# A change to a kernel

A Trainium2 kernel in Tile. Each change is traced through the code before it is run; then its result is given, and at the end why.

## The inputs

From the reference program:

~~~python
D_MODEL = 1024
BATCH = 1
SEQ = 256
DEPTH = 1
SB_HEADS = 8
SB_HEAD_DIM = 64
SB_WIDTH = SB_HEADS * SB_HEAD_DIM
SB_BLOCK = 128
GLA_HEADS = 4
GLA_DK = 64
GLA_DV = 128
GLA_KW = GLA_HEADS * GLA_DK
GLA_VW = GLA_HEADS * GLA_DV
GLA_RANK = 16
GLA_TAU = 16.0
GLA_CHUNK = 64
D_FF = 2816
CONV_WIDTH = 3
EPS = 1e-6
IN_SIZES = (SB_WIDTH, SB_WIDTH, SB_WIDTH,
            GLA_KW, GLA_KW, GLA_VW, GLA_VW,
            GLA_RANK,
            D_MODEL, D_MODEL)
IN_TOTAL = sum(IN_SIZES)
D_POOL = D_MODEL // 2
POOL_WINDOWS = (2, 4, 8, 16)
N_POOL_GROUPS = len(POOL_WINDOWS)
POOL_GROUP_DIM = D_POOL // N_POOL_GROUPS
V_HEAD_DIM = 64
N_HEADS = (D_MODEL // 2) // V_HEAD_DIM
D_ATTN = N_HEADS * V_HEAD_DIM
D_MIX = D_POOL + D_ATTN
QK_NOPE_DIM = 64
QK_ROPE_DIM = 32
QK_DIM = QK_NOPE_DIM + QK_ROPE_DIM
Q_LORA_RANK = D_MODEL // 4
KV_LORA_RANK = D_MODEL // 8
ROPE_THETA = 10000.0
Q_BLOCK = 128
D_IN_PROJ = D_POOL + Q_LORA_RANK + KV_LORA_RANK + QK_ROPE_DIM
N_EXPERTS = 32
def setup_inputs(seed=0):
    out = dict(first_inputs(seed))
    for name, value in second_inputs(seed + 1).items():
        if name != "x":
            out[name + "_2"] = value
    return out
def setup_inputs(seed=0):
    import zlib
    import numpy as np
    out = dict(_drawn_inputs(seed))
    spreads = {}
    factors = {'b_gate': 2.955, 'conv_b': 3.005, 'b_gate_up_2': 8.0, 'b_down_2': 8.0, 'b_router_2': 3.091}
    for name, (base, spread) in spreads.items():
        noise = np.random.default_rng([zlib.crc32(name.encode()), seed]).standard_normal(out[name].shape)
        drawn = base * np.exp(spread * noise) if base else spread * noise
        out[name] = __import__('jax').numpy.asarray(drawn.astype(out[name].dtype))
    for name, factor in factors.items():
        out[name] = (out[name] * factor).astype(out[name].dtype)
    return out
~~~

## The kernel

This version passes the check below. Parts that the changes do not touch are left out, as marked.

~~~python
from contextlib import ExitStack
import numpy as np
import concourse.bass as bass
import concourse.tile as tile
from concourse import mybir
F32 = mybir.dt.float32
F32R = mybir.dt.float32r
BF16 = mybir.dt.bfloat16
I32 = mybir.dt.int32
U32 = mybir.dt.uint32
AF = mybir.ActivationFunctionType
OP = mybir.AluOpType
AX = mybir.AxisListType
PSUM = bass.MemoryType.PSUM
PE = mybir.EngineType.PE
P = 128
T = 256
D = 1024
DC = 8
NF = 22
NE = 32
CAP = 64
EPS = 1e-6
NEG = -1.0e30
RING_A = 3
RING_B = 2
RING_C = 6
RING = RING_A + RING_B + RING_C
QSCALE = 96.0 ** -0.5
ALPHA = 1.702
LIMIT = 7.0
VEC = {}
# ... lines 33 to 38 left out
NVEC = _n
CST = {}
# ... lines 41 to 45 left out
NCST = _n
# ... lines 47 to 52 left out
TWO_PI = 6.283185307179586
MAGIC = 12582912.0
PI_LO = 3.1415925
TWO_PI_PARTS = (6.28125, 0.0019350051879882812, 3.0199159795074593e-07)
W_IN_ORDER = (("gqk", 1536), ("gv", 2048), ("sbq", 0), ("sbk", 512), ("sbv", 1024), ("gr", 2560),
# ... lines 58 to 61 left out
    def put(name, v):
        a, b = CST[name]
        c[:, a:b] = v
    put("suf", np.where(i[:, None] >= i[None, :], -1.0, 0.0))
    same = (i[:, None] // 64) == (i[None, :] // 64)
# ... lines 67 to 141 left out
def build(nc, tc, a, out, dump=lambda name, ap: None, upto=99):
    ctx = ExitStack()
    mm = nc.tensor.matmul
    act = nc.scalar.activation
    vtt = nc.vector.tensor_tensor
    vts = nc.vector.tensor_scalar
    stt = nc.vector.scalar_tensor_tensor
    with ctx:
        enter = ctx.enter_context
        enter(tc.manual_schedule(engines={PE, mybir.EngineType.SP}))
        cp = enter(tc.tile_pool(name="cp", bufs=1))
        ring = [enter(tc.tile_pool(name="ra", bufs=RING_A))] * RING_A
        aux = enter(tc.tile_pool(name="aux", bufs=4, space=PSUM))
        front = ExitStack()
        fenter = front.enter_context
        mmp = fenter(tc.tile_pool(name="mm", bufs=4, space=PSUM))
        hl = fenter(tc.tile_pool(name="hl", side="right", bufs=3))
        fc = fenter(tc.tile_pool(name="fc", side="right", bufs=1))
        rs = fenter(tc.tile_pool(name="rs", side="right", bufs=1))
        phase = ExitStack()
        ctx.push(phase)
        def table(name, after=None):
            phase.close()
            with tc.issue_after(after.ins) if after else ExitStack():
                pre = tc.keep_in_program_order(nc.scalar.preload_act_table_set(name))
            phase.enter_context(tc.issue_after(pre.ins if hasattr(pre, "ins") else pre))
        LNEXP = "natural_log_exp_and_others"
        table(LNEXP)
        def load(pool, name, shape, ap, rows=P):
            t = pool.tile(shape, F32, name=name)
            nc.sync.dma_start(out=t if rows == P else t[0:rows, :], in_=ap)
            return t
        def ring_tile():
            ring.append(ring.pop(0))
            return ring[-1].tile([P, 4096], F32, name="w")
        def wload(ap, n=4096):
            t = ring_tile()
            nc.sync.dma_start(out=t[:, :n], in_=ap)
            return t
        def eload(i):
            t = ring_tile()
            cuts = (0, 4096) if i < 6 * NE - 4 else (0, 2048, 4096) if i < 6 * NE - 1 else (0, 2048, 3072, 4096)
            for p, q in zip(cuts, cuts[1:]):
                nc.sync.dma_start(out=t[:, p:q], in_=a["wexp"][i // 6, i % 6, :, p:q])
            return t
        def bank(pool, name):
            return pool.tile([P, 512], F32, name=name)
        xs = ExitStack()
        xp = xs.enter_context(tc.tile_pool(name="xp", side="right", bufs=1))
        xT = xp.tile([P, DC, T], F32, name="xT")
# ... lines 192 to 200 left out
        def vec(name, j=0, n=1):
            s = VEC[name][0]
            return vecs[:, s + j:s + j + n]
        def const(name):
            s, e = CST[name]
            return cst[:, s:e]
        def const2(name):
            s, e = CS2[name]
            return cst2[:, s:e]
        ident = const2("ident")
        ones = cp.tile([P, P], F32, name="ones")
        nc.vector.memset(ones, 1.0)
        nones = fc.tile([P, P], F32, name="nones")
        nc.vector.memset(nones, -1.0)
        def rstd(ps, n, name, y=None):
            u = rs.tile([P, T], F32, name="rs_u")
            l = rs.tile([P, T], F32, name="rs_l")
            if y is None:
                y = rs.tile([P, T], F32, name=name)
# ... lines 220 to 227 left out
        def split(src, n, name="", pool=None):
            shape = [P, n]
            hi = (pool or hl).tile(shape, F32R, name=name + "hi")
            lo = (pool or hl).tile(shape, F32R, name=name + "lo")
            act(hi, src, AF.Copy)
            vtt(lo, src, hi[:].bitcast(F32), op=OP.subtract)
            return hi, lo
        def split3(src, k, n):
            hi = hl.tile([P, 1024], F32R, name="hi")
            lo = hl.tile([P, 1024], F32R, name="lo")
            hv = hi[:].rearrange("p (k n) -> p k n", k=k)
            lv = lo[:].rearrange("p (k n) -> p k n", k=k)
            act(hv, src, AF.Copy)
            vtt(lv, src, hv.bitcast(F32), op=OP.subtract)
            return hv, lv
        def unit_b(ps, hv, lv, xh, xl, nk, start=True, stop=True):
            for k in range(nk):
                mm(ps, hv[:, k, :], xh[:, k, :], start=start and k == 0, stop=False, skip_group_check=True)
                mm(ps, hv[:, k, :], xl[:, k, :], start=False, stop=False, skip_group_check=True)
            for k in range(nk):
                mm(ps, lv[:, k, :], xh[:, k, :], start=False, stop=stop and k == nk - 1, skip_group_check=True)
# ... lines 249 to 279 left out
        def run(gen):
            for _ in gen:
                pass
        def fill(gens, n):
            for _ in range(n):
                while gens:
                    try:
                        next(gens[0])
                        break
                    except StopIteration:
                        gens.pop(0)
        def colsum(sq, nk, ps, start=True, stop=True):
            for k in range(nk):
                mm(ps, ones, sq[:, k, :], start=start and k == 0, stop=stop and k == nk - 1, skip_group_check=True)
        sq = xp.tile([P, DC, T], F32, name="sq")
        xh = xp.tile([P, DC, T], F32R, name="xh")
        xl = xp.tile([P, DC, T], F32R, name="xl")
# ... lines 297 to 304 left out
        ap1 = ats.enter_context(tc.tile_pool(name="ap1", side="right", bufs=1))
        tp = ats.enter_context(tc.tile_pool(name="tp", side="right", bufs=2))
# ... lines 307 to 309 left out
        def s2():
            return ap1.tile([P, 512], F32, name="s2", bufs=3)
        wt = {}
        for j, (name, _) in enumerate(W_IN_ORDER):
            wt[name] = (lambda j=j: wload(a["win"][j].rearrange("p k n -> p (k n)")))
        gqk = ap1.tile([P, 4, T], F32, name="gqk")
        gq, gk = gqk[:, 0:2, :], gqk[:, 2:4, :]
        vv = ap1.tile([P, 4, 512], F32, name="vv")
        gv, sbv = vv[:, 0:2, :], vv[:, 2:4, :]
        qk = ap1.tile([P, 8, T], F32, name="qk")
        sbq, sbk = qk[:, 0:4, :], qk[:, 4:8, :]
        gr = ap1.tile([P, 4, T], F32, name="gr")
        gates = ap1.tile([P, 16, T], F32, name="gates")
        r0 = rs.tile([P, T], F32, name="r0")
        rcol = fc.tile([P, 2], F32, name="rcol")
        r0b = r0[:].unsqueeze(1).to_broadcast([P, 2, T])
        def ev_cols(dst, scale=None):
            def f(j, ps):
                o, i = dst[:, 2 * j:2 * j + 2, :], ps[:].rearrange("p (a t) -> p a t", a=2)
                if scale is None:
                    vtt(o, i, r0b, op=OP.mult)
                else:
                    stt(o, i, scale, r0b, op0=OP.mult, op1=OP.mult)
            return f
        def ev_gqk(j, ps):
            ev_cols((gq, gk)[j], (0.125, None)[j])(0, ps)
        def ev_rows(dst):
            def f(tt, ps):
                act(dst[:, tt, :], ps, AF.Copy, scale=rcol[:, tt:tt + 1])
            return f
        def later(f):
            yield from f()
# ... lines 342 to 349 left out
        wgs = tuple(ap1.tile([P, DC, 16], F32R, name=n) for n in ("wgh", "wgl"))
# ... lines 351 to 354 left out
        gaT = ap1.tile([16, T], F32, name="gaT")
        vtt(gaT, gaps[:16, :T], r0[0:16, :], op=OP.mult)
        rps = bank(aux, "aux")
        for tt in range(2):
# ... lines 359 to 373 left out
        for tt in range(2):
# ... lines 375 to 378 left out
        ls = ap1.tile([P, 2, 256], F32, name="ls")
        act(t1, aps, AF.Abs)
        act(t1, t1, AF.Exp, scale=-1.0)
# ... lines 382 to 390 left out
        cums = ap1.tile([P, 2, 4, 64], F32, name="ls")
# ... lines 392 to 394 left out
        qdki = ap1.tile([P, 4, T], F32, name="qdki")
        qd, ki = qdki[:, 0:2, :], qdki[:, 2:4, :]
        ke = ap1.tile([P, 2, T], F32, name="ke")
        fl = lambda t: (t if isinstance(t, bass.AP) else t[:]).rearrange("p k t -> p (k t)")
        dec = ap1.tile([P, 2, 4], F32, name="dec")
        act(e1, cumf, AF.Exp)
        vtt(fl(qd), fl(gq), e1, op=OP.mult)
        e2 = s2()
        act(e2, cumf, AF.Exp, scale=-1.0)
        vtt(fl(ki), fl(gk), e2, op=OP.mult)
# ... lines 405 to 409 left out
        vtt(fl(ke), fl(gk), e3, op=OP.mult)
        fill(fillers, 2)
        gm = ap1.tile([P, 1, 128], I32, name="gm")
        nc.vector.tensor_copy(gm[:, 0, :], const("glamask"))
        attT = ap1.tile([P, 2, 4, 128], F32, name="attT")
        nc.gpsimd.memset(attT, 0.0)
        kps = bank(aux, "aux")
        for tt in range(2):
# ... lines 418 to 428 left out
        ket = ap1.tile([P, 2, 2, 128], F32, name="ls")
# ... lines 430 to 445 left out
        S = ap1.tile([P, 3, 2, 128], F32, name="S")
# ... lines 447 to 452 left out
        og = [bank(aux, "aux") for _ in range(2)]
# ... lines 454 to 465 left out
        og_s = ap1.tile([P, 2, 2, T], F32, name="gqk")
        gsq = ap1.tile([P, 2, 512], F32, name="attT")
# ... lines 468 to 475 left out
        gl = ap1.tile([P, 2, 512], F32, name="qdki")
# ... lines 477 to 479 left out
        act(gl, gl, AF.Exp, scale=-0.5)
        vtt(gl[:].rearrange("p a b -> p (a b)"), gl[:].rearrange("p a b -> p (a b)"),
            og_s[:].rearrange("p a b t -> p (a b t)"), op=OP.mult)
        bmask = ap1.tile([P, 128], BF16, name="bmask")
        nc.vector.tensor_copy(bmask, const("sbmask"))
        bid = fc.tile([P, 128], BF16, name="bid")
        nc.vector.tensor_copy(bid, ident)
        sh = ap1.tile([P, 4, T], F32R, name="sh")
        sl = ap1.tile([P, 4, T], F32R, name="sl")
        fill(fillers, 5)
        def sb_z(h):
# ... lines 491 to 498 left out
            l = tp.tile([P, 512], F32, name="t1")[:, :384]
            sp = tp.tile([P, 512], F32, name="t2")[:, :384]
# ... lines 501 to 505 left out
        def sb_c(z, sp):
            suf = const("suf")
            mm(z[:, 0:256], suf, sp[:, 0:256], start=False, stop=False, skip_group_check=True)
            mm(z[:, 128:256], nones, sp[:, 256:384], start=False, stop=False, skip_group_check=True)
            mm(z[:, 256:384], suf, sp[:, 256:384], start=False, stop=True, skip_group_check=True)
            w = tp.tile([P, 512], F32, name="t3")[:, :384]
            act(w, z[:, :384], AF.Exp)
            return w
        def sb_o(h, w, ops):
            o = ops[(h % 2) * 64:(h % 2) * 64 + 64, 0:256]
            mm(o, sbv[:, 0, h * 64:(h + 1) * 64], w[:, 0:256], start=True, stop=False, skip_group_check=True)
            mm(o[:, 128:256], sbv[:, 1, h * 64:(h + 1) * 64], w[:, 256:384], start=False, stop=True,
               skip_group_check=True)
        def sb():
            for p in range(4):
                zz = [sb_z(2 * p + i) for i in range(2)]
                yield
                ww = [sb_c(*v) for v in zz]
                yield
                o = bank(mmp, "mm")
                for i in range(2):
                    sb_o(2 * p + i, ww[i], o)
                act(sh[:, p, :], o[:, :T], AF.Copy)
                vtt(sl[:, p, :], o[:, :T], sh[:, p, :].bitcast(F32), op=OP.subtract)
                yield
# ... lines 531 to 535 left out
        for i, _ in enumerate(sb()):
# ... lines 537 to 541 left out
        posi = ap1.tile([P, T], I32, name="posi")
        nc.gpsimd.dma_start(out=posi, in_=a["pos"].to_broadcast([P, T]))
        rope = const("rope")
        cs = fc.tile([P, T], F32, name="cs")
# ... lines 546 to 560 left out
        bg2 = fc.tile([P, 16], F32, name="bg2")
        vts(bg2, vec("b_gate", 0, 16), 0.5, None, op0=OP.mult)
        ghl = xp.tile([P, DC, T], F32R, name="sq")
# ... lines 564 to 576 left out
        yh = ap1.tile([P, DC, T], F32R, name="vv")
        yl = ap1.tile([P, DC, T], F32R, name="qk")
        wv = [w[:].rearrange("p (k n) -> p k n", k=4) for w in wb]
        for c2 in range(4):
# ... lines 581 to 588 left out
            ya = tp.tile([P, 512], F32, name="t1")
            yb = tp.tile([P, 512], F32, name="t2")
# ... lines 591 to 597 left out
        fh = xp.tile([P, DC, T], F32R, name="xh")
        flo = xp.tile([P, DC, T], F32R, name="xl")
        fg = xp.tile([P, DC, T], F32, name="sq")
# ... lines 601 to 603 left out
        def ev_out(t0):
            def f(j, ps):
# ... lines 606 to 610 left out
                q = tp.tile([P, 2, T], F32, name="t3")
# ... lines 612 to 621 left out
        def ffn_split(w, i):
            v = w[:].rearrange("p (k n) -> p k n", k=DC)
            return zip(*[split3(v[:, :, (2 * i + s) * 128:(2 * i + s + 1) * 128], DC, 128) for s in range(2)])
# ... lines 625 to 631 left out
        ring.extend([enter(tc.tile_pool(name="rb", side="left", bufs=RING_B))] * RING_B)
        tp = xs.enter_context(tc.tile_pool(name="fp", side="right", bufs=2))
        table("gelu_apprx_tanh_and_others")
        acc = [bank(aux, "aux") for _ in range(4)]
        apad = [tp.tile([P, T + 2], F32, name="apad%d" % i, bufs=1) for i in range(2)]
# ... lines 637 to 639 left out
        def ffn_pair(j, hv, lv):
# ... lines 641 to 645 left out
            g = tp.tile([P, T], F32, name="ffg")
            vtt(g, ps[:, T:2 * T], rf, op=OP.mult)
            b = tp.tile([P, T], F32, name="ffb")
# ... lines 649 to 653 left out
            hi = tp.tile([P, T], F32R, name="ffh", bufs=4)
            lo = tp.tile([P, T], F32R, name="ffl", bufs=4)
# ... lines 656 to 658 left out
        def ffn_out(k, hv, lv, cs=range(8), first=False, last=False):
            hi, lo = actq[k]
            for c in cs:
                o = acc[c // 2][:, (c % 2) * T:(c % 2 + 1) * T]
                w1 = hv[:, c * 128:(c + 1) * 128]
                w2 = lv[:, c * 128:(c + 1) * 128]
                mm(o, w1, hi, start=first and c % 2 == 0, stop=False, skip_group_check=True)
                mm(o, w1, lo, start=False, stop=False, skip_group_check=True)
                mm(o, w2, hi, start=False, stop=last, skip_group_check=True)
# ... lines 668 to 692 left out
        bX = enter(tc.tile_pool(name="bX", side="left", bufs=1))
        bx = ExitStack()
        b2x = bx.enter_context(tc.tile_pool(name="b2x", side="left", bufs=1))
        X = bX.tile([P, DC, T], F32, name="X")
        vh = b2x.tile([P, DC, T], F32R, name="vh")
        vl = b2x.tile([P, DC, T], F32R, name="vl")
        gfa = fc.tile([P, DC], F32, name="gfa")
# ... lines 700 to 708 left out
        for c2 in range(4):
            q = tp.tile([P, 2, 2, T], F32, name="nsq", bufs=2)
# ... lines 711 to 714 left out
            for i in range(2):
                q_ = tp.tile([P, T], F32, name=("ffh", "ffl")[i], bufs=4)
                vtt(q_, q[:, i, 0, :], q[:, i, 1, :], op=OP.add)
                sums.append(q_)
        y12 = b2x.tile([P, 2, T], F32, name="y12")
        r1, r12 = y12[:, 0, :], y12[:, 1, :]
        r12b = r12.unsqueeze(1).to_broadcast([P, 2, T])
        def norms():
# ... lines 723 to 726 left out
            u12 = tp.tile([P, 2, T], F32, name="u12", bufs=1)
            l12 = tp.tile([P, 2, T], F32, name="l12", bufs=1)
# ... lines 729 to 741 left out
        def ev_qkv(j, ps):
            if j == 0:
                vtt(qkv["qkl"][:, 0:2, :], ps[:].rearrange("p (a t) -> p a t", a=2), r12b, op=OP.mult)
            else:
                vtt(qkv["qkl"][:, 2, :], ps[:, 0:T], r12, op=OP.mult)
                vtt(qkv["kr"], ps[0:64, T:2 * T], r12[0:64, :], op=OP.mult)
# ... lines 748 to 751 left out
        b2 = front.enter_context(tc.tile_pool(name="b2", side="right", bufs=1))
# ... lines 753 to 759 left out
        wexp = [eload(i) for i in range(RING_A + RING_B - 2)]
        qkl = qkv["qkl"] = b2.tile([P, 3, T], F32, name="qkl")
        kr = qkv["kr"] = b2.tile([64, T], F32, name="kr")
        run(head)
        upad = b2.tile([P, 4, T + 16], F32, name="pa")
        nc.gpsimd.memset(upad[:, :, 0:16], 0.0)
        def ev_u(j, ps):
            vtt(upad[:, 2 * j:2 * j + 2, 16:], ps[:].rearrange("p (a t) -> p a t", a=2), r12b, op=OP.mult)
        ufill = [tile_b(w2s[1], DC, vh, vl, ev_u)]
        fill(ufill, 2)
        q2 = b2.tile([P, 3, T], F32, name="diff")
# ... lines 771 to 774 left out
        ra = b2.tile([P, 2, T], F32, name="pt", bufs=2)
        rb = b2.tile([P, 2, T], F32, name="pt", bufs=2)
# ... lines 777 to 779 left out
        act(rb, rb, AF.Exp, scale=-0.5)
# ... lines 781 to 790 left out
        ps = bank(mmp, "mm")
        mm(ps[64:128, 0:T], const("ksel")[0:64, :], kr, start=True, stop=True)
        krd = b2.tile([P, T], F32, name="krd")
        nc.vector.tensor_copy(krd[64:128, :], ps[64:128, 0:T])
        fill(ufill, 9)
        q4 = b2x.tile([P, 8, T], F32, name="vh")
        k4 = b2x.tile([P, 8, T], F32, name="vl")
        for i in range(2):
            nc.vector.tensor_copy(k4[64:128, 4 * i:4 * i + 4, :], krd[64:128, :].unsqueeze(1).to_broadcast([64, 4, T]))
        V = b2.tile([P, 2, 512], F32, name="V")
# ... lines 801 to 818 left out
        for tt in range(2):
# ... lines 820 to 822 left out
        sA = b2.tile([P, 4, T + 16], F32, name="pb")
        sB = b2.tile([P, 4, T + 16], F32, name="pc")
        W = T + 16
# ... lines 826 to 830 left out
        tmp = b2.tile([P, 4, 16], F32, name="ptmp")
        diff = b2.tile([P, 4, T], F32, name="diff")
        yp = b2.tile([P, 4, T], F32, name="pc")
# ... lines 834 to 839 left out
        q3 = b2.tile([P, 4, T], F32, name="pb")
        mh = b2.tile([P, DC, T], F32R, name="wq")
        ml = b2.tile([P, DC, T], F32R, name="ml")
# ... lines 843 to 864 left out
        bmla = b2.tile([P, 128], BF16, name="bmla")
        nc.vector.tensor_copy(bmla, const("mlamask"))
        def mla_s(h):
# ... lines 868 to 872 left out
            mx = b2.tile([P, 2], F32, name="mx", bufs=3)
# ... lines 874 to 876 left out
            pr = b2.tile([P, 384], F32, name="pr", bufs=3)
            sm = b2.tile([P, 2], F32, name="sm", bufs=3)
# ... lines 879 to 884 left out
        def mla_t(pr):
            ps = bank(mmp, "mm")
            for i in range(3):
                nc.tensor.transpose(ps[:, i * 128:(i + 1) * 128], pr[:, i * 128:(i + 1) * 128], ident)
            pt = b2.tile([P, 384], F32, name="pt", bufs=2)
            nc.scalar.copy(pt, ps[:, 0:384])
            return pt
        def mla_o(p, pts):
            ops = bank(mmp, "mm")
            for st_ in range(2):
                for i in range(2):
                    h = 2 * p + i
                    o = ops[i * 64:i * 64 + 64, 128 * st_:256]
                    mm(o, V[:, st_, h * 64:(h + 1) * 64], pts[i][:, 256 * st_:256 + 128 * st_], start=st_ == 0,
                       stop=st_ == 1, skip_group_check=True)
            act(q3[:, p, :], ops[:, 0:T], AF.Square)
            act(mh[:, 4 + p, :], ops[:, 0:T], AF.Copy, scale=vec("out_attn", p))
            stt(ml[:, 4 + p, :], ops[:, 0:T], vec("out_attn", p), mh[:, 4 + p, :].bitcast(F32),
                op0=OP.mult, op1=OP.subtract)
# ... lines 904 to 918 left out
        def out_part(half, ys, first):
            for k in range(4):
                kc = 4 * half + k
                hi, lo = split(wo2[half][:, k * 1024:(k + 1) * 1024], 1024)
                for tt in range(2):
                    s_ = slice(tt * 128, (tt + 1) * 128)
                    for nh in range(2):
                        n_ = slice(nh * 512, (nh + 1) * 512)
                        for part in range(3):
                            mm(ys[tt][nh], (mh, ml, mh)[part][:, kc, s_], (hi, hi, lo)[part][:, n_],
                               start=first and k == 0 and part == 0, stop=k == 3 and part == 2, skip_group_check=True)
                    yield
        def residual():
            for tt in range(2):
                for c in range(DC):
                    mm(yb[tt][c // 4][:, (c % 4) * 128:(c % 4 + 1) * 128], X[:, c, tt * 128:(tt + 1) * 128], ident,
                       start=c % 4 == 0, stop=False, skip_group_check=True)
                yield
        pm_ = pool_mix()
        hd = heads()
        res = residual()
        outp = [out_part(0, yb, False)]
        next(pm_)
        for step, _ in enumerate(hd):
# ... lines 943 to 947 left out
            if prs_done[0] and len(wexp) < RING_A + RING_B + 1:
                bx.close()
                ring[:0] = [enter(tc.tile_pool(name="rc", side="left", bufs=1))]
# ... lines 951 to 955 left out
        x2m = bX.tile([P, 2, D], F32, name="X")
        x2 = x2m
        for tt in range(2):
# ... lines 959 to 962 left out
        for _ in range(3):
            next(op1)
        sta = bank(mmp, "mm")
        for tt in range(2):
# ... lines 967 to 969 left out
        rt_ = b2.tile([P, 2], F32, name="rt_")
        vts(rt_, sta[:, 0:2], 1.0 / 512, EPS, op0=OP.mult, op1=OP.add)
        act(rt_, rt_, AF.Ln)
        act(rt_, rt_, AF.Exp, scale=-0.5)
        for tt in range(2):
# ... lines 975 to 979 left out
        ring[:0] = [enter(tc.tile_pool(name="rd", side="left", bufs=RING_C - 1))] * (RING_C - 1)
        mo = enter(tc.tile_pool(name="mo", side="right", bufs=1))
        rt = ExitStack()
        rp = rt.enter_context(tc.tile_pool(name="rp", side="right", bufs=1))
        pm = rt.enter_context(tc.tile_pool(name="pm", bufs=4, space=PSUM))
# ... lines 985 to 987 left out
        def token_rstd(name, src, junk):
            ss = mo.tile([P, 2, 2], F32, name="ss")
# ... lines 990 to 992 left out
            u = mo.tile([P, 2], F32, name="tr_u")
            l = mo.tile([P, 2], F32, name="tr_l")
            r = mo.tile([P, 2], F32, name=name)
# ... lines 996 to 1004 left out
        hT = rp.tile([P, 2, DC, 128], F32, name="hT")
        lps = bank(pm, "pm")
        for tt in range(2):
# ... lines 1008 to 1014 left out
        for tt in range(2):
# ... lines 1016 to 1018 left out
        for tt in range(2):
            for nh in range(2):
                mm(y[tt][nh], ident, x2m[:, tt, nh * 512:(nh + 1) * 512], start=True, stop=False, skip_group_check=True)
        rm = token_rstd("rm", lambda tt, nh: x2m[:, tt, nh * 512:(nh + 1) * 512],
                        rp.tile([P, 512], F32, name="junk"))
        lg = rp.tile([P, 2, NE], F32, name="lg")
        for tt in range(2):
            stt(lg[:, tt, :], lps[:, tt * NE:(tt + 1) * NE], rm[:, tt:tt + 1], br, op0=OP.mult, op1=OP.add)
        dump("lg", lg)
        mx = rp.tile([P, 2, 8], F32, name="rmx")
        ix = rp.tile([P, 2, 8], U32, name="rix")
        ixf = rp.tile([P, 2, 4], F32, name="rixf")
        g4 = rp.tile([P, 2, 4], F32, name="g4")
        gs = rp.tile([P, 2], F32, name="gs")
        for tt in range(2):
            nc.vector.max(mx[:, tt, :], lg[:, tt, :])
            nc.vector.max_index(ix[:, tt, :], mx[:, tt, :], lg[:, tt, :])
            vts(g4[:, tt, :], mx[:, tt, 0:4], mx[:, tt, 0:1], None, op0=OP.subtract)
            act(g4[:, tt, :], g4[:, tt, :], AF.Exp, accum_out=gs[:, tt:tt + 1])
        nc.vector.reciprocal(gs, gs)
        nc.vector.tensor_copy(ixf, ix[:, :, 0:4])
        vtt(g4, g4, gs[:].unsqueeze(2).to_broadcast([P, 2, 4]), op=OP.mult)
        oh = rp.tile([P, 8, NE], F32, name="roh")
        og = rp.tile([P, 8, NE], F32, name="rog")
        flat8 = lambda t: t[:].rearrange("p a b -> p (a b)").unsqueeze(2).to_broadcast([P, 8, NE])
        vtt(oh, const2("iota32").unsqueeze(1).to_broadcast([P, 8, NE]), flat8(ixf), op=OP.is_equal)
        vtt(og, oh, flat8(g4), op=OP.mult)
        M = rp.tile([P, 2, NE], F32, name="M")
        G = mo.tile([P, 2, NE], F32, name="G")
        nc.vector.tensor_reduce(M, oh[:].rearrange("p (t k) e -> p t e k", t=2), axis=AX.X, op=OP.add)
        nc.vector.tensor_reduce(G, og[:].rearrange("p (t k) e -> p t e k", t=2), axis=AX.X, op=OP.add)
        ps = bank(pm, "pm")
        uex = const2("uex")
# ... lines 1052 to 1056 left out
        pos = mo.tile([P, 2, NE], F32, name="pos1")
        stt(pos[:].rearrange("p a e -> p (a e)"), ps[:, 0:64], 1.0, M[:].rearrange("p a e -> p (a e)"),
            op0=OP.add, op1=OP.mult)
        cf = mo.tile([1, 3, NE], F32, name="cf")
        over = mo.tile([1, 7], F32, name="over")
        word = mo.tile([1, 7], I32, name="word")
        for b in range(3):
            stt(cf[:, b, :], ps[0:1, 64:96], float((b + 1) * CAP), const2("pow2")[0:1, :], op0=OP.is_gt, op1=OP.mult)
        nc.vector.tensor_reduce(over[:, 0:6], cf[:].rearrange("p b (h e) -> p (b h) e", h=2), axis=AX.X, op=OP.add)
        vtt(over[:, 6:7], over[:, 0:1], over[:, 1:2], op=OP.add)
        nc.vector.tensor_copy(word, over)
        rt.close()
        wk = enter(tc.tile_pool(name="wk", side="right", bufs=1))
        pgu = enter(tc.tile_pool(name="pgu", bufs=1, space=PSUM))
        pg = enter(tc.tile_pool(name="pg", bufs=2, space=PSUM))
        iota = const2("iota")
        def onehots(es, scale, name, block=0, t=None):
            if t is None:
                t = wk.tile([P, 2, len(es) * CAP], F32, name=name)
            for i, e in enumerate(es):
                for tt in range(2):
                    nc.gpsimd.tensor_scalar(t[:, tt, i * CAP:(i + 1) * CAP], iota[:, block * CAP:(block + 1) * CAP],
                                            pos[:, tt, e:e + 1], scale(e, tt), op0=OP.is_equal, op1=OP.mult)
            return t
        def rcol(e, tt):
            return rm[:, tt:tt + 1]
        def gcol(e, tt):
            return G[:, tt, e:e + 1]
        def gather(xg, oh, n, part):
            per = 512 // n
            ps = bank(pg, "tr")
            for j in range(per):
                for tt in range(2):
                    c = part * per + j
                    mm(ps[:, j * n:(j + 1) * n], x2m[:, tt, c * 128:(c + 1) * 128], oh[:, tt, :], start=tt == 0,
                       stop=tt == 1)
            cs_ = slice(part * per, (part + 1) * per)
            vtt(xg[:, cs_, :], ps[:].rearrange("p (a b) -> p a b", a=per),
                gf2[:, cs_].unsqueeze(2).to_broadcast([P, per, n]), op=OP.mult)
        def scatter(og, ot):
            ops = bank(pg, "tr")
            for tt in range(2):
                nc.tensor.transpose(ops[:, tt * 128:(tt + 1) * 128], og[:, tt, :], ident)
            nc.scalar.copy(ot, ops[:, 0:T])
        def hidden(e, xg, wg, wu, um):
            gu = [bank(pgu, "g"), bank(pgu, "u")]
            for i, ws in enumerate((wg, wu)):
                for hf in range(2):
                    q = 32 * (2 * i + hf)
                    mm(gu[i][hf * 64:hf * 64 + 64, :], ident[q:q + 32, q + e:q + e + 1].to_broadcast([32, CAP]),
                       bgu[q:q + 32, :], start=True, stop=False, skip_group_check=True)
                for k in range(DC):
                    for hf in range(2):
                        mm(gu[i][hf * 64:hf * 64 + 64, :], xg[:, k, :],
                           ws[k // 4][:, (k % 4) * D + hf * 512:(k % 4) * D + (hf + 1) * 512],
                           start=False, stop=k == DC - 1, skip_group_check=True)
                t = wk.tile([P, 512], F32, name="sg")
                if i == 0:
                    vts(um, gu[0], LIMIT, None, op0=OP.min)
                    act(t, um, AF.Sigmoid, scale=ALPHA)
                    vtt(um, um, t, op=OP.mult)
                else:
                    vts(t, gu[1], LIMIT, -LIMIT, op0=OP.min, op1=OP.max)
                    stt(um, t, 1.0, um, op0=OP.add, op1=OP.mult)
        def turn(um, at=None):
            ps = bank(pg, "tr")
            for j in range(4):
                nc.tensor.transpose(ps[:, j * 128:(j + 1) * 128], um[:, j * 128:(j + 1) * 128], ident)
            if at is None:
                at = wk.tile([P, 4, 2, CAP], F32, name="sg")
            nc.scalar.copy(at[:], ps[:].rearrange("p (a b c) -> p a b c", a=4, b=2))
            return at
        def down(at, wd):
            ps = bank(pg, "tr")
            for k in range(DC):
                for dh in range(2):
                    mm(ps[dh * 64:dh * 64 + 64, :], at[:, k % 4, k // 4, :],
                       wd[k // 4][:, (k % 4) * D + dh * 512:(k % 4) * D + (dh + 1) * 512],
                       start=k == 0, stop=k == DC - 1, skip_group_check=True)
            return ps
        def down_half(at, wdh):
            ps = bank(pg, "tr")
            for k in range(DC):
                r_ = slice((k % 2) * 64, (k % 2) * 64 + 64)
                mm(ps[r_, :], at[:, k % 4, k // 4, :], wdh[:, k * 512:(k + 1) * 512], start=k < 2, stop=k >= DC - 2,
                   skip_group_check=True)
            return ps
        def over_if(e, block):
            w = words[2 * (block - 1) + e // 16]
            return tc.If(((w >> (e % 16)) & 1) > 0, preferred_fallthrough_block=False)
        def over_hidden(e, w, block=1):
            onehots([e], rcol, "", block, oh_x)
            gather(xg_x, oh_x, CAP, 0)
            hidden(e, xg_x, w[0:2], w[2:4], stash[block - 1])
            if block < 3:
                with over_if(e, block + 1):
                    over_hidden(e, w, block + 1)
        def over_down(e, wd, block=1):
            onehots([e, e], gcol, "", block, og_x)
            scatter(og_x, ot_x)
            st_ = stash[block - 1]
            at_ = turn(st_)
            for dh, ps in enumerate(down_half(at_, w) for w in wd) if e == NE - 1 else ((None, down(at_, wd)),):
                nc.scalar.copy(st_, ps)
                for tt in range(2):
                    for d_ in range(2) if dh is None else (dh,):
                        r_ = slice(d_ * 64, d_ * 64 + 64) if dh is None else slice(0, 128)
                        mm(y[tt][d_], ot_x[r_, tt * 128:(tt + 1) * 128], st_[r_, :], start=False, stop=False,
                           skip_group_check=True)
            if block < 3:
                with over_if(e, block + 1):
                    over_down(e, wd, block + 1)
        def pair_onehots(e):
            return onehots([e, e + 1], rcol, "oh"), onehots([e, e + 1], gcol, "og")
        def combine(ot, ds, tt, rows=slice(0, 128), halves=(0, 1)):
            for dh in halves:
                mm(y[tt][dh], ot[rows, tt * 128:(tt + 1) * 128], ds[rows, dh * 512:(dh + 1) * 512], start=False,
                   stop=False, skip_group_check=True)
        def xg_tile():
            return wk.tile([P, DC, 2 * CAP], F32, name="xg")
        def ot_tile():
            return wk.tile([P, T], F32, name="ot", bufs=2)
        bdn = load(wk, "ds", [P, D], a["bdn"], rows=NE)
        gt = ot_tile()
        oh, og = pair_onehots(0)
        xg = xg_tile()
        for part in range(2):
            gather(xg, oh, 2 * CAP, part)
        ot = ot_tile()
        scatter(og, ot)
        ps = bank(pg, "tr")
        for tt in range(2):
            nc.tensor.transpose(ps[0:NE, tt * 128:(tt + 1) * 128], G[:, tt, :], ident)
        nc.scalar.copy(gt[0:NE, :], ps[0:NE, 0:T])
        pend = None
        for e in range(NE):
            while len(wexp) < 6 * e + 6:
                wexp.append(eload(len(wexp)))
            wg, wu, wd = (wexp[6 * e + 2 * i:6 * e + 2 * i + 2] for i in range(3))
            odd = e % 2
            um = wk.tile([P, 512], F32, name="um")
            if e == NE - 1:
                for nh in range(2):
                    ps = bank(pg, "tr")
                    mm(ps, ones[0:1, :], gfin[0:1, nh * 512:(nh + 1) * 512], start=True, stop=True)
                    nc.scalar.copy(gfin[:, nh * 512:(nh + 1) * 512], ps)
            hidden(e, xg[:, :, odd * CAP:(odd + 1) * CAP], wg, wu, um)
            if e == 0:
                for tt in range(2):
                    for nh in range(2):
                        mm(y[tt][nh], gt[0:NE, tt * 128:(tt + 1) * 128], bdn[0:NE, nh * 512:(nh + 1) * 512], start=False, stop=False,
                           skip_group_check=True)
            while len(wexp) < min(6 * e + 4 + RING, 6 * NE):
                wexp.append(eload(len(wexp)))
            if e == 0:
                at = turn(um)
            elif not odd:
                combine(*pend, 0)
                at = turn(um)
                combine(*pend, 1)
            elif e + 1 < NE:
                oh, og = pair_onehots(e + 1)
                xg = xg_tile()
                gather(xg, oh, 2 * CAP, 0)
                at = turn(um)
                gather(xg, oh, 2 * CAP, 1)
                ot_next = ot_tile()
                scatter(og, ot_next)
            else:
                combine(ot, ds, 0, slice(0, 64))
                at = turn(um, wk.tile([P, 4, 2, 2 * CAP], F32, name="xg")[:, :, :, 0:CAP])
                combine(ot, ds, 1, slice(0, 64))
                ot_last = ot_tile()
                scatter(onehots([e, e], gcol, "og"), ot_last)
            if not odd:
                ds = wk.tile([P, D], F32, name="ds")
            if e < NE - 1:
                ps = down(at, wd)
                for dh in range(2):
                    nc.scalar.copy(ds[odd * 64:odd * 64 + 64, dh * 512:(dh + 1) * 512], ps[dh * 64:dh * 64 + 64, :])
            if e == NE - 2:
                spare = ring_tile()
                stash = [spare[:, i * 512:(i + 1) * 512] for i in range(4)]
                gfin = spare[:, 2048:3072]
                xg_x = spare[:, 3072:3584].rearrange("p (k n) -> p k n", k=DC)
                oh_x = spare[:, 3584:3712].rearrange("p (a n) -> p a n", a=2)
                og_x = spare[:, 3712:3968].rearrange("p (a n) -> p a n", a=2)
                ot_x = stash[3][:, 0:T]
                nc.sync.dma_start(out=gfin[0:1, :], in_=a["gfin"])
                _, any_ = nc.values_load_multi_w_load_instructions(word[:, 6:7], min_val=0, max_val=131070)
                with tc.If(any_[0] > 0, preferred_fallthrough_block=False):
                    _, words = nc.values_load_multi_w_load_instructions(word[:, 0:6], min_val=0, max_val=65535)
                    nc.gpsimd.memset(spare[:, 0:2048], 0.0)
                    wx = [ring_tile() for _ in range(4)]
                    for x in range(NE):
                        with over_if(x, 1):
                            for i in range(4):
                                nc.sync.dma_start(out=wx[i], in_=a["wexp"][x, i])
                            over_hidden(x, wx)
                            for i in range(2):
                                nc.sync.dma_start(out=wx[i], in_=a["wexp"][x, 4 + i])
                            over_down(x, wx[0:2])
            while len(wexp) < min(6 * e + 6 + RING, 6 * NE):
                wexp.append(eload(len(wexp)))
            if odd and e + 1 < NE:
                pend = (ot, ds)
                ot = ot_next
        ds = wk.tile([P, D], F32, name="ds")
        ss = mo.tile([P, 2, 2], F32, name="ss")
        junk = wk.tile([P, 512], F32, name="sg")
        res = [stash[0:2], stash[2:4]]
        table(LNEXP, nc.scalar.copy(ds[:, 0:512], down_half(at, wd[0])))
        ps = down_half(at, wd[1])
        nc.scalar.copy(ds[:, 512:768], ps[:, 0:256])
        nc.vector.tensor_copy(ds[:, 768:1024], ps[:, 256:512])
        for tt in range(2):
            combine(ot_last, ds, tt, halves=(0,))
            act(junk, y[tt][0], AF.Square, accum_out=ss[:, tt, 0:1])
            vtt(res[tt][0], y[tt][0], gfin[:, 0:512], op=OP.mult)
        for tt in range(2):
            combine(ot_last, ds, tt, halves=(1,))
        u, b, r, l = (mo.tile([P, 2], F32, name=n) for n in ("fin_u", "fin_b", "fin_r", "fin_l"))
        vts(b, ss[:, :, 0], 1.0 / D, EPS, op0=OP.mult, op1=OP.add)
        for tt in range(2):
            c = slice(tt, tt + 1)
            act(junk, y[tt][1], AF.Square, accum_out=ss[:, tt, 1:2])
            act(l[:, c], ss[:, tt, 1:2], AF.Ln, scale=1.0 / D, bias=b[:, c])
            act(r[:, c], l[:, c], AF.Exp, scale=-0.5)
            stt(u[:, c], ss[:, tt, 1:2], 1.0 / D, b[:, c], op0=OP.mult, op1=OP.add)
            stt(u[:, c], r[:, c], u[:, c], r[:, c], op0=OP.mult, op1=OP.mult)
# ... lines 1287 to 1289 left out
        for tt in range(2):
            act(res[tt][0], res[tt][0], AF.Copy, scale=rf[tt])
            stt(res[tt][1], y[tt][1], rf[tt], gfin[:, 512:1024], op0=OP.mult, op1=OP.mult)
            for nh in range(2):
                nc.sync.dma_start(out=out[0, tt * 128:(tt + 1) * 128, nh * 512:(nh + 1) * 512], in_=res[tt][nh])
def kernel(**inputs):
    import concourse.bacc as _bacc
    from concourse.bass_utils import run_bass_kernel_spmd as _run
    nc = _bacc.Bacc("TRN2", target_bir_lowering=False, num_devices=1)
    arrays = layout(inputs)
    a = {k: nc.dram_tensor("in_" + k, v.shape, mybir.dt.from_np(v.dtype), kind="ExternalInput").ap()
         for k, v in arrays.items()}
    out = nc.dram_tensor("out_0", (1, T, D), F32, kind="ExternalOutput").ap()
    with tile.TileContext(nc) as tc:
        build(nc, tc, a, out)
    r = _run(nc, [{"in_" + k: v for k, v in arrays.items()}], core_ids=[0])
    return r.results[0]["out_0"]
~~~

## The check

Each version is built for the chip and then run in the instruction-level simulator with its race detector on. The run must end, and the outputs must be finite and agree with the reference within bounds. A version can fail by a data race, a semaphore race, a deadlock, NaN or inf, wrong values, a read of memory that it has not written, or a refusal by the build. The simulator fills memory that was never written with NaN and refuses most reads of bytes that still belong to an earlier tile. Tile gives a tile its slot at its first write; tiles of one tag take their slots in the order in which the code first writes them, while other ready work may be reordered; a deadlock over slots is found when the kernel is built.

## Change 1, to the kernel above

~~~diff
--- before.py
+++ after.py
@@ -26,6 +26,7 @@
 RING_B = 2
 RING_C = 6
 RING = RING_A + RING_B + RING_C
+EARLY = 2
 QSCALE = 96.0 ** -0.5
 ALPHA = 1.702
 LIMIT = 7.0
@@ -1057,22 +1058,23 @@
         pos = mo.tile([P, 2, NE], F32, name="pos1")
         stt(pos[:].rearrange("p a e -> p (a e)"), ps[:, 0:64], 1.0, M[:].rearrange("p a e -> p (a e)"),
             op0=OP.add, op1=OP.mult)
-        cf = mo.tile([1, 3, NE], F32, name="cf")
-        over = mo.tile([1, 7], F32, name="over")
-        word = mo.tile([1, 7], I32, name="word")
+        cf = rp.tile([1, 3, NE], F32, name="cf")
+        over = rp.tile([1, 8], F32, name="over")
+        word = mo.tile([1, 8], I32, name="word")
         for b in range(3):
             stt(cf[:, b, :], ps[0:1, 64:96], float((b + 1) * CAP), const2("pow2")[0:1, :], op0=OP.is_gt, op1=OP.mult)
         nc.vector.tensor_reduce(over[:, 0:6], cf[:].rearrange("p b (h e) -> p (b h) e", h=2), axis=AX.X, op=OP.add)
-        vtt(over[:, 6:7], over[:, 0:1], over[:, 1:2], op=OP.add)
+        nc.vector.tensor_reduce(over[:, 6:7], cf[:, 0, 0:EARLY], axis=AX.X, op=OP.add)
+        nc.vector.tensor_reduce(over[:, 7:8], over[:, 2:4], axis=AX.X, op=OP.add)
+        vtt(over[:, 6:7], over[:, 6:7], over[:, 7:8], op=OP.add)
         nc.vector.tensor_copy(word, over)
         rt.close()
         wk = enter(tc.tile_pool(name="wk", side="right", bufs=1))
         pgu = enter(tc.tile_pool(name="pgu", bufs=1, space=PSUM))
         pg = enter(tc.tile_pool(name="pg", bufs=2, space=PSUM))
         iota = const2("iota")
-        def onehots(es, scale, name, block=0, t=None):
-            if t is None:
-                t = wk.tile([P, 2, len(es) * CAP], F32, name=name)
+        def onehots(es, scale, name, block=0):
+            t = wk.tile([P, 2, len(es) * CAP], F32, name=name)
             for i, e in enumerate(es):
                 for tt in range(2):
                     nc.gpsimd.tensor_scalar(t[:, tt, i * CAP:(i + 1) * CAP], iota[:, block * CAP:(block + 1) * CAP],
@@ -1144,30 +1146,32 @@
         def over_if(e, block):
             w = words[2 * (block - 1) + e // 16]
             return tc.If(((w >> (e % 16)) & 1) > 0, preferred_fallthrough_block=False)
-        def over_hidden(e, w, block=1):
-            onehots([e], rcol, "", block, oh_x)
-            gather(xg_x, oh_x, CAP, 0)
-            hidden(e, xg_x, w[0:2], w[2:4], stash[block - 1])
-            if block < 3:
-                with over_if(e, block + 1):
-                    over_hidden(e, w, block + 1)
-        def over_down(e, wd, block=1):
-            onehots([e, e], gcol, "", block, og_x)
-            scatter(og_x, ot_x)
-            st_ = stash[block - 1]
-            at_ = turn(st_)
+        def over_hidden(e, wg, wu, um, in_turn, block=1):
+            oh_ = onehots([e], rcol, "oh", block)
+            xg_ = wk.tile([P, DC, CAP], F32, name=("ds", "xg")[in_turn % 2])
+            gather(xg_, oh_, CAP, 0)
+            hidden(e, xg_, wg, wu, um)
+        def over_down(e, wd, um, block=1):
+            ot_ = wk.tile([P, T], F32, name="um")
+            scatter(onehots([e, e], gcol, "oh", block), ot_)
+            at_ = turn(um)
             for dh, ps in enumerate(down_half(at_, w) for w in wd) if e == NE - 1 else ((None, down(at_, wd)),):
-                nc.scalar.copy(st_, ps)
+                nc.scalar.copy(um, ps)
                 for tt in range(2):
                     for d_ in range(2) if dh is None else (dh,):
                         r_ = slice(d_ * 64, d_ * 64 + 64) if dh is None else slice(0, 128)
-                        mm(y[tt][d_], ot_x[r_, tt * 128:(tt + 1) * 128], st_[r_, :], start=False, stop=False,
+                        mm(y[tt][d_], ot_[r_, tt * 128:(tt + 1) * 128], um[r_, :], start=False, stop=False,
                            skip_group_check=True)
-            if block < 3:
-                with over_if(e, block + 1):
-                    over_down(e, wd, block + 1)
-        def pair_onehots(e):
-            return onehots([e, e + 1], rcol, "oh"), onehots([e, e + 1], gcol, "og")
+        def over_rest(e, wx, um, block):
+            with over_if(e, block):
+                for i in range(4):
+                    nc.sync.dma_start(out=wx[i], in_=a["wexp"][e, i])
+                over_hidden(e, wx[0:2], wx[2:4], um, NE - 2, block)
+                for i in range(2):
+                    nc.sync.dma_start(out=wx[i], in_=a["wexp"][e, 4 + i])
+                over_down(e, wx[0:2], um, block)
+                if block < 3:
+                    over_rest(e, wx, um, block + 1)
         def combine(ot, ds, tt, rows=slice(0, 128), halves=(0, 1)):
             for dh in halves:
                 mm(y[tt][dh], ot[rows, tt * 128:(tt + 1) * 128], ds[rows, dh * 512:(dh + 1) * 512], start=False,
@@ -1176,14 +1180,16 @@
             return wk.tile([P, DC, 2 * CAP], F32, name="xg")
         def ot_tile():
             return wk.tile([P, T], F32, name="ot", bufs=2)
+        stash = wk.tile([P, 512], F32, name="stash")
+        nc.gpsimd.memset(stash, 0.0)
         bdn = load(wk, "ds", [P, D], a["bdn"], rows=NE)
         gt = ot_tile()
-        oh, og = pair_onehots(0)
+        oh = onehots([0, 1], rcol, "oh")
         xg = xg_tile()
         for part in range(2):
             gather(xg, oh, 2 * CAP, part)
         ot = ot_tile()
-        scatter(og, ot)
+        scatter(onehots([0, 1], gcol, "oh"), ot)
         ps = bank(pg, "tr")
         for tt in range(2):
             nc.tensor.transpose(ps[0:NE, tt * 128:(tt + 1) * 128], G[:, tt, :], ident)
@@ -1206,56 +1212,61 @@
                     for nh in range(2):
                         mm(y[tt][nh], gt[0:NE, tt * 128:(tt + 1) * 128], bdn[0:NE, nh * 512:(nh + 1) * 512], start=False, stop=False,
                            skip_group_check=True)
-            while len(wexp) < min(6 * e + 4 + RING, 6 * NE):
-                wexp.append(eload(len(wexp)))
+                first_words = nc.values_load_multi_w_load_instructions(word[:, 0:2], min_val=0, max_val=65535)[1]
+            words = first_words
+            if odd and e >= EARLY:
+                with over_if(e, 1):
+                    over_hidden(e, wg, wu, stash, e)
+                    if e == NE - 1:
+                        over_down(e, wd, stash)
+            if odd:
+                while len(wexp) < min(6 * e + 4 + RING, 6 * NE):
+                    wexp.append(eload(len(wexp)))
             if e == 0:
                 at = turn(um)
             elif not odd:
                 combine(*pend, 0)
                 at = turn(um)
                 combine(*pend, 1)
+                if e >= EARLY:
+                    with over_if(e, 1):
+                        over_hidden(e, wg, wu, stash, e)
             elif e + 1 < NE:
-                oh, og = pair_onehots(e + 1)
+                oh = onehots([e + 1, e + 2], rcol, "oh")
                 xg = xg_tile()
                 gather(xg, oh, 2 * CAP, 0)
                 at = turn(um)
                 gather(xg, oh, 2 * CAP, 1)
                 ot_next = ot_tile()
-                scatter(og, ot_next)
+                scatter(onehots([e + 1, e + 2], gcol, "oh"), ot_next)
             else:
                 combine(ot, ds, 0, slice(0, 64))
                 at = turn(um, wk.tile([P, 4, 2, 2 * CAP], F32, name="xg")[:, :, :, 0:CAP])
                 combine(ot, ds, 1, slice(0, 64))
                 ot_last = ot_tile()
-                scatter(onehots([e, e], gcol, "og"), ot_last)
+                scatter(onehots([e, e], gcol, "oh"), ot_last)
+            while len(wexp) < min(6 * e + 4 + RING, 6 * NE):
+                wexp.append(eload(len(wexp)))
             if not odd:
                 ds = wk.tile([P, D], F32, name="ds")
             if e < NE - 1:
                 ps = down(at, wd)
                 for dh in range(2):
                     nc.scalar.copy(ds[odd * 64:odd * 64 + 64, dh * 512:(dh + 1) * 512], ps[dh * 64:dh * 64 + 64, :])
+            if EARLY <= e < NE - 1:
+                with over_if(e, 1):
+                    over_down(e, wd, stash)
             if e == NE - 2:
                 spare = ring_tile()
-                stash = [spare[:, i * 512:(i + 1) * 512] for i in range(4)]
+                res = [[spare[:, (2 * tt + nh) * 512:(2 * tt + nh + 1) * 512] for nh in range(2)] for tt in range(2)]
                 gfin = spare[:, 2048:3072]
-                xg_x = spare[:, 3072:3584].rearrange("p (k n) -> p k n", k=DC)
-                oh_x = spare[:, 3584:3712].rearrange("p (a n) -> p a n", a=2)
-                og_x = spare[:, 3712:3968].rearrange("p (a n) -> p a n", a=2)
-                ot_x = stash[3][:, 0:T]
                 nc.sync.dma_start(out=gfin[0:1, :], in_=a["gfin"])
-                _, any_ = nc.values_load_multi_w_load_instructions(word[:, 6:7], min_val=0, max_val=131070)
-                with tc.If(any_[0] > 0, preferred_fallthrough_block=False):
+                _, rest = nc.values_load_multi_w_load_instructions(word[:, 6:7], min_val=0, max_val=262143)
+                with tc.If(rest[0] > 0, preferred_fallthrough_block=False):
                     _, words = nc.values_load_multi_w_load_instructions(word[:, 0:6], min_val=0, max_val=65535)
-                    nc.gpsimd.memset(spare[:, 0:2048], 0.0)
                     wx = [ring_tile() for _ in range(4)]
                     for x in range(NE):
-                        with over_if(x, 1):
-                            for i in range(4):
-                                nc.sync.dma_start(out=wx[i], in_=a["wexp"][x, i])
-                            over_hidden(x, wx)
-                            for i in range(2):
-                                nc.sync.dma_start(out=wx[i], in_=a["wexp"][x, 4 + i])
-                            over_down(x, wx[0:2])
+                        over_rest(x, wx, stash, 1 if x < EARLY else 2)
             while len(wexp) < min(6 * e + 6 + RING, 6 * NE):
                 wexp.append(eload(len(wexp)))
             if odd and e + 1 < NE:
@@ -1264,7 +1275,6 @@
         ds = wk.tile([P, D], F32, name="ds")
         ss = mo.tile([P, 2, 2], F32, name="ss")
         junk = wk.tile([P, 512], F32, name="sg")
-        res = [stash[0:2], stash[2:4]]
         table(LNEXP, nc.scalar.copy(ds[:, 0:512], down_half(at, wd[0])))
         ps = down_half(at, wd[1])
         nc.scalar.copy(ds[:, 512:768], ps[:, 0:256])
~~~

### Trace

1. The diff, hunk by hunk.
- `EARLY = 2` is a new constant.
- Router tail: `cf` and `over` move from pool `mo` to `rp`. `over` and `word` widen to 8. `over[:, 6:7]` becomes a combination of early block-1 bits and block-2 bits.
- `onehots` loses its `t` argument and always takes a `wk` tile.
- `over_hidden` takes `oh` and an `xg_` under tag `("ds", "xg")[in_turn % 2]`. `over_down` takes `ot_` under tag `um` and onehots under `oh`. `over_rest` is new. `pair_onehots` and tag `og` go.
- Before the loop: `stash` is a `wk` tile, memset by GpSimd, and the scatter onehots use tag `oh`.
- In the loop: `first_words` is loaded at e = 0, `over_if` blocks sit inside each expert from 2 on, the `eload` loops move, and the e = 30 block uses `spare` for `res` and `gfin` and calls `over_rest`.
- Tail: `res` is no longer rebuilt from `stash`.

2. Flag words. `over[:, 0:6]` is written by the first reduce over `cf[:, b, :]`, in order b0h0, b0h1, b1h0, b1h1, and so on. `over[:, 6:7]` sums experts 0 and 1 of block 1. `over[:, 7:8]` sums `over[:, 2:4]`, both halves of block 2. All 8 columns are written before `tensor_copy(word, over)`. The largest value of column 6 is 3 + 2·65535 = 131073, under `max_val=262143`. A third-block overflow implies a second-block one, so the rest test loses nothing. Moving `cf` and `over` to `rp` is harmless, since their last reader precedes `rt.close()`. Closed by those lines.

3. Index into `words`. `over_if(e, 1)` reads `words[0 + e // 16]`, so index 0 or 1, and `first_words` loads `word[:, 0:2]`. At e = 30 `words` is rebound to six values inside the If, and at e = 31 `words = first_words` restores it. Closed.

4. Ring slots. `RING` is 3 + 2 + 6 = 11. For e = 2 the middle loop loads up to index 6·2+4+11−1 = 26, whose slot held index 15 = 6·2+3, the second `wu` tile. On even trips that loop now stands after `over_hidden`, the last reader of `wu`. On odd trips it follows the odd If. The last loop reaches 6e+16, whose slot held 6e+5, after `over_down`. At e = 30, indices 186 to 191 stay live (6 slots), and `spare` plus four `wx` take 5: exactly 11, over indices 181 to 185, all of expert 30 and read already. Closed.

5. Tag `oh`, one slot because `wk` has `bufs=1` and no override. Odd trip e = 3: `oh = onehots([4, 5], rcol, "oh")`, gather 0, `turn(um)`, gather 1, then `scatter(onehots([4, 5], gcol, "oh"), ot_next)`. The second tile is first written after the last read of the first in code order. The If blocks stand before or after whole uses. Closed.

6. Tag `sg`, also one slot. Who holds it when an If runs on an even trip? At e = 2: `hidden` writes `t` under `sg` twice, reads finish, and then `at = turn(um)` takes `at = wk.tile([P, 4, 2, CAP], F32, name="sg")` and writes it with `nc.scalar.copy(at[:], ...)`. Next comes `combine(*pend, 1)`, then the new lines:
`if e >= EARLY: with over_if(e, 1): over_hidden(e, wg, wu, stash, e)`.
Inside, `hidden` calls `t = wk.tile([P, 512], F32, name="sg")` and writes it by `act(t, um, AF.Sigmoid, scale=ALPHA)`. The reader of the first tile, `ps = down(at, wd)`, comes after the If.

7. Can that settle? The slot of `at` is released only after all its accessors, the matmuls of `down(at, wd)` among them. Those are PE instructions, and `manual_schedule(engines={PE, ...})` keeps PE in the code's order, so they follow the If's PE matmuls. An If block is also scheduled as a unit, so `down` cannot be slipped between its instructions. The `act` into `t` waits for the slot; the slot waits for `down`; `down` waits for the If block that contains the `act`. The block must be scheduled whatever the runtime flag says, because it is traced unconditionally. This is a cycle over one slot, found when the kernel is built, and it first occurs at e = 2. No line gives `sg` a second slot.

8. Same question on odd trips. At e = 3 the If stands before `at = turn(um)`, and the previous trip's `at` was read by `down` already. `xg_` takes tag `xg` after `hidden(e, xg[:, :, 64:128], ...)`, the last read of the pair's tile. These close. On even trips `xg_` takes `ds` after `combine(*pend, 1)` and before the new `ds`, so that tag closes too.

9. The `over_rest` call at e = 30 passes `NE - 2`, even, so `xg_` takes `ds`. At that point `ds` holds expert 30's rows 0:64, which `combine(ot, ds, 0, slice(0, 64))` reads at e = 31. `ds` has one slot, so this is a second cycle of the same kind.

10. At e = 31 the odd If also calls `over_down(e, wd, stash)`, whose `ot_` takes tag `um`. The live `um` was written by `hidden(31)` and is read later by `turn(um, ...)`. One slot again: a third cycle. On other trips `over_down` follows `turn(um)`, and there the tag closes.

11. Space: `stash` adds 512·4 = 2048 bytes per partition, and the lost `og` frees 2·128·4 = 1024, so `wk` grows by about 1 KiB. The full total cannot be formed from the printed lines.

12. Remaining accesses. `stash` is fully memset and then written in full by `hidden` before `over_down` reads it under the same flag. `res` and `gfin` lie in `spare` columns 0:3072, disjoint, and are written before the output DMAs. No uninitialised read appears.

13. Weighing. The `sg` cycle of step 7 is certain on every schedule, independent of routing data, and met first at e = 2; the `ds` and `um` cycles follow. All are cycles over slots found during the build, ahead of any simulated value. A space refusal is a remote alternative. The forecast is a deadlock.

Verdict before the run: it deadlocks (chance of passing: 3 in 100).

### Result

The version deadlocked.

~~~text
DeadlockException: Deadlock detected!
Tile sg_5796 (needed by I-5733, BassTileConditionalBlock from kernel.py::1232) is waiting for a slot of tag 'sg' (without tag= or offset=, a tile's tag is its name) of pool 'wk' (bufs=1); all of that tag's slots are held by sg_5729.
If the tiles on a line above must be live at the same time, raise bufs= for their tag or give some of them another tag.
  line 1313, in kernel: with tile.TileContext(nc) as tc:
~~~

## Trying a fix

Steps 6 and 7 found this fault: the block wants `sg_5796` for `t` in `hidden` while `sg_5729`, read later by `down(at, wd)`, holds the one slot of tag `sg` in `wk`. The `ds` and `um` cycles of steps 9 and 10 are mended too, without extra slots.

~~~diff
--- before.py
+++ after.py
@@ -1147,7 +1147,8 @@
             w = words[2 * (block - 1) + e // 16]
             return tc.If(((w >> (e % 16)) & 1) > 0, preferred_fallthrough_block=False)
-        def over_hidden(e, wg, wu, um, in_turn, block=1):
+        def over_hidden(e, wg, wu, um, in_turn, block=1, xg_=None):
             oh_ = onehots([e], rcol, "oh", block)
-            xg_ = wk.tile([P, DC, CAP], F32, name=("ds", "xg")[in_turn % 2])
+            if xg_ is None:
+                xg_ = wk.tile([P, DC, CAP], F32, name=("ds", "xg")[in_turn % 2])
             gather(xg_, oh_, CAP, 0)
             hidden(e, xg_, wg, wu, um)
@@ -1167,5 +1168,5 @@
                 for i in range(4):
                     nc.sync.dma_start(out=wx[i], in_=a["wexp"][e, i])
-                over_hidden(e, wx[0:2], wx[2:4], um, NE - 2, block)
+                over_hidden(e, wx[0:2], wx[2:4], um, NE - 2, block, xg_x)
                 for i in range(2):
                     nc.sync.dma_start(out=wx[i], in_=a["wexp"][e, 4 + i])
@@ -1218,6 +1219,4 @@
                 with over_if(e, 1):
                     over_hidden(e, wg, wu, stash, e)
-                    if e == NE - 1:
-                        over_down(e, wd, stash)
             if odd:
                 while len(wexp) < min(6 * e + 4 + RING, 6 * NE):
@@ -1227,9 +1226,9 @@
             elif not odd:
                 combine(*pend, 0)
-                at = turn(um)
                 combine(*pend, 1)
                 if e >= EARLY:
                     with over_if(e, 1):
                         over_hidden(e, wg, wu, stash, e)
+                at = turn(um)
             elif e + 1 < NE:
                 oh = onehots([e + 1, e + 2], rcol, "oh")
@@ -1254,5 +1253,5 @@
                 for dh in range(2):
                     nc.scalar.copy(ds[odd * 64:odd * 64 + 64, dh * 512:(dh + 1) * 512], ps[dh * 64:dh * 64 + 64, :])
-            if EARLY <= e < NE - 1:
+            if e >= EARLY:
                 with over_if(e, 1):
                     over_down(e, wd, stash)
@@ -1261,4 +1260,5 @@
                 res = [[spare[:, (2 * tt + nh) * 512:(2 * tt + nh + 1) * 512] for nh in range(2)] for tt in range(2)]
                 gfin = spare[:, 2048:3072]
+                xg_x = spare[:, 3072:3584].rearrange("p (k n) -> p k n", k=DC)
                 nc.sync.dma_start(out=gfin[0:1, :], in_=a["gfin"])
                 _, rest = nc.values_load_multi_w_load_instructions(word[:, 6:7], min_val=0, max_val=262143)
~~~

On even trips the block now ends its use of `sg` before `at` is written. `xg_x` occupies free columns 3072:3584 of `spare`, so live `ds` and `xg` stay untouched at e = 30. At e = 31 `over_down` follows `turn(um, ...)`, when `um` is free, and `at` keeps `xg`. No tile is added. The unseen space total and scheduling or register limits around the many blocks remain the risk; a pass is more likely than not. Chance of passing: 77 in 100.

The patched version passed the check.

The run confirms that the patched version builds and agrees with the reference; it was not run on a chip. The patch cures the slot cycle. It gives up having `turn(um)` between the two `combine(*pend, ...)` calls on even trips, and at e = 31 `over_down` comes later, behind the last `scatter`. The edits for `ds` and `um` were not tested alone, so their need is not proven.

## Why change 1 failed

The rule comes from the message and the code's order: with one slot, a tile can be first written only after the last use of the tile before it, so the build cannot order the code if that use is kept behind the block that needs the slot, as `manual_schedule` keeps the PE matmuls of `down(at, wd)` here. Before the change the overflow block stood at e = 30, after `down(at, wd)` had read `at`, and its gathered input lay in `spare`.

On a chip. The build stops while the instructions are being ordered, so no program exists and nothing reaches a chip.

The trace in hindsight. Steps 6 and 7 decided it, and the message and the passing run bear them out.

Step 9's second cycle, over `ds` in `over_rest` at e = 30, is avoided in the patched version: `xg_x` is cut from `spare` columns 3072:3584 and passed in. Step 10's third, over `um` at e = 31, is avoided by calling `over_down` after `turn(um, ...)`. The build stopped at `sg`, so neither was shown by a run. Step 11 left the space total open; the patched version adds no tile to the pools and was built, so its space fits, though the total remains unprinted.

To carry over. When a conditional block that takes tiles of a single-slot tag is inserted between a tile's write and its last read, check every tag the called helpers take inside it, such as `sg` in `hidden`, against the tiles still live across the block, because where `manual_schedule` keeps PE in the code's order a PE reader placed after the block cannot free the slot first.
